# A change to a kernel

A Trainium2 kernel in raw Bass. Each change is traced through the code before it is run; then its result is given, and at the end why.

## The inputs

From the reference program:

~~~python
D_MODEL = 1024
BATCH = 1
SEQ = 1024
DEPTH = 2
CHUNK = 64
N_MIXERS = 2
EPS = 1e-6
RET_HEADS = 4
RET_QK_DIM = D_MODEL // RET_HEADS
RET_V_DIM = 2 * D_MODEL // RET_HEADS
RET_QK_WIDTH = RET_HEADS * RET_QK_DIM
RET_WIDTH = RET_HEADS * RET_V_DIM
ROPE_BASE = 10000.0
ATT_HEADS = 16
ATT_HEAD_DIM = 2 * D_MODEL // ATT_HEADS
ATT_WIDTH = ATT_HEADS * ATT_HEAD_DIM
LEFT_CHUNKS = 8
BAND = (LEFT_CHUNKS + 1) * CHUNK
MAX_REL = 2 * CHUNK
N_RET_LAYERS = (DEPTH + 1) // 2
N_ATT_LAYERS = DEPTH // 2
DEPTH_2 = 1
POOL_WINDOWS = (2, 4, 8, 16)
POOL_WIDTH = D_MODEL // 2
POOL_GROUP = POOL_WIDTH // len(POOL_WINDOWS)
N_HEADS = 8
QK_NOPE = 64
QK_ROPE = 32
QK_HEAD = QK_NOPE + QK_ROPE
V_HEAD = 64
ATTN_WIDTH = N_HEADS * V_HEAD
Q_LORA = D_MODEL // 4
KV_LORA = D_MODEL // 8
MIX_WIDTH = POOL_WIDTH + ATTN_WIDTH
IN_SPLITS = (POOL_WIDTH, POOL_WIDTH, Q_LORA, KV_LORA, QK_ROPE, ATTN_WIDTH)
IN_WIDTH = sum(IN_SPLITS)
ROPE_THETA = 10000.0
Q_BLOCK = 128
def setup_inputs(seed=0):
    out = dict(first_inputs(seed))
    for name, value in second_inputs(seed + 1).items():
        if name != "x":
            out[name + "_2"] = value
    return out
def setup_inputs(seed=0):
    import zlib
    import numpy as np
    out = dict(_drawn_inputs(seed))
    spreads = {}
    factors = {'att_q_g': 8.0,
     'att_k_g': 8.0,
     'att_rel_bias': 2.772,
     'ada_b_2': 6.256,
     'norm_g_2': 6.959,
     'pool_scale_2': 8.0,
     'g_q_lat_2': 8.0,
     'w_uq_2': 5.587,
     'g_kv_lat_2': 8.0,
     'g_qnorm_2': 8.0,
     'g_knorm_2': 8.0}
    for name, (base, spread) in spreads.items():
        noise = np.random.default_rng([zlib.crc32(name.encode()), seed]).standard_normal(out[name].shape)
        drawn = base * np.exp(spread * noise) if base else spread * noise
        out[name] = __import__('jax').numpy.asarray(drawn.astype(out[name].dtype))
    for name, factor in factors.items():
        out[name] = (out[name] * factor).astype(out[name].dtype)
    return out
~~~

## The kernel

This version passes the check below. Parts that the changes do not touch are left out, as marked.

~~~python
from contextlib import ExitStack
import math
import numpy as np
import concourse.bass as bass
from concourse import mybir
F32 = mybir.dt.float32
F32R = mybir.dt.float32r
I32 = mybir.dt.int32
ALU = mybir.AluOpType
ACT = mybir.ActivationFunctionType
AX = mybir.AxisListType
P = 128
D = 1024
S = 1024
NT = S // P
# ... lines 16 to 30 left out
LH, LQK, LNOPE, LROPE, LV = 8, 96, 64, 32, 64
# ... lines 32 to 61 left out
RING = 4
# ... lines 63 to 82 left out
WSLOTS, PRODUCT, OUT, UP = _ring()
# ... lines 84 to 98 left out
def raw_pair(l, p):
    order = (R11, R12, R22, R21)
    j = order[p % 4]
    if l < 2:
        return j, FIRST_BLOCK[l + 1] + 8 * l + p // 4 + 1
    return j, 48 + (1 if p % 4 < 3 else 0) + p // 4 + 1
def build_program(nc, t):
    with ExitStack() as ctx:
# ... lines 107 to 143 left out
        w_hi = place("w_hi", 128, [P, RING, 512], F32R)
        w_lo = place("w_lo", 136, [P, RING, 512], F32R)
# ... lines 146 to 214 left out
        l_t = [[[place(f"l_t{n}{k}{low}", at + 4 * low, [P, NT, P], F32R) for low in range(2)]
                for k, at in enumerate(row)] for n, row in enumerate(((96, 48), (112, 120)))]
        l_p = [place(f"l_p{n}", at, [P, S]) for n, at in enumerate((56, 108, 104))]
        l_pT = [[[place(f"l_pT{low}{n}{c}", at, [P, 4, 2 * P], F32R) for c, at in enumerate(row)]
                 for n, row in enumerate(rows)] for low, rows in enumerate((((144, 148), (152, 156)), ((160, 60), (196, 200))))]
        raw_mix = [place(f"raw_mix{j}", 4 * j, [P, 1024]) for j in range(4)]
        sb("arena", [P, ARENA * 256])
        ld = [sem(f"raw_in{j}") for j in range(5)]
        second_in = sem("second_in")
        w_rounded, w_split, w_used = sem("w_rounded"), sem("w_split"), sem("w_used")
# ... lines 225 to 274 left out
        def out_end(l, c):
            return OUT[l, c] + PAIRS[l] // 2
# ... lines 277 to 325 left out
        def w_source(n):
            kind = WSLOTS[n]
            if kind[0] == "P":
                _, s, i, j = kind
                nw = BLOCKS[s][3]
                if i == 0 and s - 1 in FIRST_BLOCK[0:3]:
                    return second_quad(s)[:, 2 * j:2 * j + 2]
                return raw_quad(SOURCE[i], s)[:, 2 * j:2 * j + 2]
            if kind[0] == "U":
                j, e = (R11, R12, R22)[kind[1] // 2], kind[1] % 2
            else:
                _, l, c, k = kind
                slot = c * (PAIRS[l] // 2) + k
                j, e = raw_pair(l, slot // 2)[0], slot % 2
                if l == 2:
                    return raw_mix[j][:, 512 * e:512 * e + 512]
            return raw[j][:, 512 * e:512 * e + 512]
        def w_ring(ring, n):
            kind = WSLOTS[n]
            if kind[0] == "U":
                if ring is w_lo:
                    return up_lo[kind[1] // 2][:, kind[1] % 2]
                return (w_hi if kind[1] < 4 else w_lo)[:, n % RING]
            if kind[0] == "P":
                nw = BLOCKS[kind[1]][3]
                return ring[:, n % RING].rearrange("p (k n) -> p k n", k=2)[:, :, 0:nw]
            return ring[:, n % RING]
# ... lines 353 to 365 left out
        def o_pair(tensors, l, a, kp):
            if l == 0:
                return tensors[a][:, kp // 2, 2 * (kp % 2):2 * (kp % 2) + 2]
            return tensors[a][:, 2 * kp:2 * kp + 2, :]
# ... lines 370 to 373 left out
        def o_split_count(l, a, kp):
            return O_SPLITS[l] + a * (PAIRS[l] // 4) + kp + 1
# ... lines 376 to 416 left out
        def l_head_half(h, k, c, low):
            return l_t[h % 2][k][low][0:LQK, 4 * c:4 * c + 4]
# ... lines 419 to 428 left out
        def _(sp):
            def load_raw(j, s):
# ... lines 431 to 433 left out
                sp.dma_start(raw_quad(j, s), t["w"][w0:w0 + 4, :, c0:c0 + nw].rearrange("k p n -> p k n"))\
                    .then_inc(ld[j], 16)
            def load_second(l):
                s = FIRST_BLOCK[l] + 1
                if l:
                    sp.wait_ge(w_used, out_end(l - 1, 3))
                nw, w0 = BLOCKS[s][3], BLOCKS[s][0]
                sp.dma_start(second_quad(s), t["w"][w0:w0 + 4, :, 0:nw].rearrange("k p n -> p k n")).then_inc(second_in, 16)
            def load_pair(l, p):
                j, _ = raw_pair(l, p)
                w0 = out_rows(l, p)
                sp.dma_start((raw_mix if l == 2 else raw)[j][:, :].rearrange("p (k n) -> p k n", k=2),
                             t["w"][w0:w0 + 2].rearrange("k p n -> p k n")).then_inc(ld[j], 16)
            def load_up(p):
                j, w0 = (R11, R12, R22)[p], MIX0 + 32 + (4, 0, 2)[p]
                sp.dma_start(raw[j][:, :].rearrange("p (k n) -> p k n", k=2),
                             t["w"][w0:w0 + 2].rearrange("k p n -> p k n")).then_inc(ld[j], 16)
            def next_pair(l, p):
                sp.wait_ge(w_split, OUT[l, 0] + 2 * (p - 4) + 2)
# ... lines 453 to 547 left out
            def out_loads(l, first_of_next):
# ... lines 549 to 565 left out
                if first_of_next is not None:
                    for j, p in ((R11, 4), (R12, 3), (R22, 2), (R21, 1)):
                        sp.wait_ge(w_split, OUT[l, 0] + 2 * (PAIRS[l] - p) + 2)
# ... lines 569 to 621 left out
            def r_after(i):
                sp.wait_ge(w_used, product_end(11, i))
# ... lines 624 to 655 left out
            if LAST > 0:
# ... lines 657 to 672 left out
                def a_after(i):
                    sp.wait_ge(w_used, product_end(27, i))
# ... lines 675 to 692 left out
                for h in range(1, AH):
                    if h + 1 < AH:
                        sp.wait_ge(a_max, NT * h)
                        a_load_bias(h + 1)
                    sp.wait_ge(a_odone, NT * h)
                    if h + 3 < AH:
                        a_load(h + 3)
                        for a in range(2):
                            a_load_g(h + 3, a)
                sp.wait_ge(a_sdone, NT * (AH - 1))
                gate_load(1)
                sp.wait_ge(a_odone, NT * AH)
                out_loads(1, FIRST_BLOCK[2] if LAST > 1 else None)
            if LAST > 1:
                def l_second():
                    in_memory(LAT)
                    sp.dma_start(l_lat[:, :, :], rows_of(LAT).rearrange("(m p) n -> p m n", p=P)).then_inc(l_latin, 16)
                def l_first():
                    in_memory(LU)
                    sp.wait_ge(n_turned, 48)
                    for n in range(4):
                        sp.dma_start(l_u[:, n, PAD:PAD + S], rows_of(LU)[n * P:(n + 1) * P, :]).then_inc(l_uin[n], 16)
                    sp.dma_start(l_pw[:, :, :], t["pool_w"]).then_inc(l_consts, 16)
                    sp.dma_start(l_edge[:, :, :, :], t["edge"]).then_inc(l_consts, 16)
                    sp.dma_start(st[:, 184:192].bitcast(I32), t["pos2"]).then_inc(l_consts, 16)
                    sp.dma_start(qk_rows[:, 0], t["g_qnorm"][LNOPE:].partition_broadcast(P)).then_inc(l_consts, 16)
                    sp.dma_start(qk_rows[:, 1], t["g_knorm"][LNOPE:].partition_broadcast(P)).then_inc(l_consts, 16)
                def l_after(i):
                    sp.wait_ge(w_used, product_end(31, i))
                    if i == 0:
                        sp.dma_start(cos2[:, :, :], t["inv2"].partition_broadcast(P)).then_inc(l_consts, 16)
                    if i == 5:
                        in_memory(LGP)
                        for a in range(2):
                            sp.dma_start(l_o[a][:, 0:4], rows_of(LGP)[:, 512 * a:512 * a + 512].rearrange(
                                "(g p) n -> p g n", p=P)).then_inc(l_gpin, 16)
                    if i == 6:
                        in_memory(LGA)
                        for a in range(2):
                            sp.dma_start(l_o[a][:, 4:8], rows_of(LGA)[:, 512 * a:512 * a + 512].rearrange(
                                "(g p) n -> p g n", p=P)).then_inc(l_gain, 16)
                projections(2, {29: l_first, 30: l_second}, l_after)
                sp.wait_ge(l_hturned, 4 * LH)
                for n in range(4):
                    load_pair(2, n)
                sp.wait_ge(l_odone, NT * LH // 2)
                gate_load(2)
                out_loads(2, None)
            sp.wait_ge(m_st, 16 * (14 if LAST else 9))
            for b in range(4):
                sp.wait_ge(x_saved[b], 16 * (2 * (LAST + 1) + 1))
# ... lines 744 to 750 stand in the diff
                pool.wait_ge(l_sq, NT + L_ROTATED[g][1])
                if g:
                    pool.wait_ge(l_kchain, 5 + NT - DVE_SCALED)
                x1, x2, ((cos1, sin1), (cos2_, sin2_)) = query_parts(g)
                t1, t2 = (l_scratch4[:, n, 0:L_ROTATED[g][1] - L_ROTATED[g][0]] for n in range(2))
                pool.tensor_tensor(t1, x1, sin1, ALU.mult)
                pool.tensor_tensor(t2, x2, sin2_, ALU.mult)
                pool.tensor_tensor(x1, x1, cos1, ALU.mult)
                pool.tensor_tensor(x2, x2, cos2_, ALU.mult).then_inc(l_kchain, 1)
                pool.wait_ge(l_kchain, 4 + 2 * g + NT - DVE_SCALED)
                pool.tensor_tensor(x1, x1, t2, ALU.subtract)
                pool.tensor_tensor(x2, x2, t1, ALU.add).then_inc(l_kchain, 1)
            def key_rotation():
                def chained(ins, n):
                    ins.then_inc(l_kchain, 1)
                    pool.wait_ge(l_kchain, n)
                pool.wait_ge(rope_tables, 4)
                pool.wait_ge(l_consts, 16 * 6)
                pool.wait_ge(l_latin, 16)
                pool.wait_ge(w_split, product_end(31, 3))
                for n in (1, 0):
                    for e in range(2):
                        row = qk_rows[:, n, e * HR:(e + 1) * HR].unsqueeze(1).to_broadcast([P, NT, HR])
                        for c, table in enumerate((cos2, sin2)):
                            ins = pool.tensor_tensor(l_tables_[:, n, e, c], table[:, :, :], row, ALU.mult)
                chained(ins, 1)
                x1, x2 = l_lat[:, :, QLAT + KVLAT:QLAT + KVLAT + HR], l_lat[:, :, QLAT + KVLAT + HR:]
                y1, y2 = l_kr[:, :, 0:HR], l_kr[:, :, HR:]
                (cos1, sin1), (cos2_, sin2_) = [[l_tables_[:, 1, e, c] for c in range(2)] for e in range(2)]
                pool.tensor_tensor(l_fr[:, 0], x1, sin1, ALU.mult)
                pool.tensor_tensor(l_fr[:, 1], x2, sin2_, ALU.mult)
                pool.tensor_tensor(y1, x1, cos1, ALU.mult)
                chained(pool.tensor_tensor(y2, x2, cos2_, ALU.mult), 2)
                pool.tensor_tensor(y1, y1, l_fr[:, 1], ALU.subtract)
                chained(pool.tensor_tensor(y2, y2, l_fr[:, 0], ALU.add), 3)
                pool.wait_ge(w_used, product_end(31, 4))
                pool.tensor_copy(l_k[:, :, :].rearrange("p m (h n) -> p m h n", h=LH)[:, :, :, LNOPE:],
                                 l_kr[:, :, :].unsqueeze(2).to_broadcast([P, NT, LH, LROPE])).then_inc(l_rcopied, 1)
            def l_gate(h, a, scaled):
                tile = l_o[a][l_rows(h), 4 + h // 2].rearrange("p (m n) -> p m n", m=NT)
                pool.wait_ge(l_gain, 32)
                pool.wait_ge(l_added, 2 * h + a + 1)
                pool.wait_ge(l_prob, scaled)
                pool.tensor_tensor(tile, l_half(h), tile, ALU.mult).then_inc(l_gated, 1)
                pool.wait_ge(l_gated, 2 * h + a + 1)
            def a_negative_bias(h):
                pool.wait_ge(a_biasin[h % 2], 16 * (h // 2 + 1))
                pool.tensor_scalar(a_bias[:, h % 2], a_bias[:, h % 2], -1.0, None, ALU.mult).then_inc(a_negated, 1)
            def a_normed(e):
                w = min(a_tile(e)[1] + 1, LEFT + 1) * P
                pool.wait_ge(a_rinv, e + 1)
                pool.tensor_tensor(a_p[:, e % 4, 0:w], a_p[:, e % 4, 0:w],
                                   st[:, 172 + e % 4:173 + e % 4].to_broadcast([P, w]), ALU.mult).then_inc(a_prob, 1)
            end = len(WSLOTS) if LAST == 2 else PRODUCT[FIRST_BLOCK[LAST + 1], 0]
            for n in range(end):
                if LAST > 0 and n == OUT[1, 0]:
                    for h in range(2):
                        a_negative_bias(h)
                    for e in range(AH * NT):
                        a_normed(e)
                        if e // NT and e // NT + 1 < AH and e % NT == 2:
                            a_negative_bias(e // NT + 1)
                        if 14 <= e < 18:
                            low(n + e - 14)
                if LAST == 2 and n == UP[2]:
                    key_rotation()
                if LAST == 2 and n == OUT[2, 0]:
                    pool.wait_ge(l_rcopied, 1)
                    for m in range(DVE_SCALED, NT):
                        pool.wait_ge(l_rr, m + 1)
                        scale_keys(pool, m).then_inc(l_kchain, 1)
                    for g in range(2):
                        queries(g)
                    for e in range(LH * NT):
                        pool.wait_ge(l_rinv, e + 1)
                        pool.tensor_tensor(l_p[e % 3][:, :], l_p[e % 3][:, :],
                                           st[:, 136 + e % 4:137 + e % 4].to_broadcast([P, S]), ALU.mult)\
                            .then_inc(l_prob, 1)
                        h, i = divmod(e, NT)
                        if h and i == 2:
# ... lines 831 to 838 stand in the diff
                if n - OUT[1, 0] not in range(4) and n - OUT[2, 0] not in range(4):
                    low(n)
        @block.tensor
        def _(pe):
            def product(out, a_hi_, a_lo_, b_hi_, b_lo_, first, last):
                pe.matmul(out, a_hi_, b_hi_, start=first, stop=False, skip_group_check=True)
                pe.matmul(out, a_hi_, b_lo_, start=False, stop=False, skip_group_check=True)
                return pe.matmul(out, a_lo_, b_hi_, start=False, stop=last, skip_group_check=True)
            def turn_half(l, a, tiles):
                pe.wait_ge(n_xn, 8 * l + 4 * a + 4)
                for k in tiles:
                    if turn_place(a, k) >= 4:
                        turned_evac(pe, l, a, (k + 4) % 8)
                    elif a:
                        turned_evac(pe, l, 0, k)
                    for b in range(4):
                        rows = x_first if l == 0 and a else xn
                        tr = pe.transpose(ps[:, 4 + k % 4, b * P:(b + 1) * P], rows[:, b, k * P:(k + 1) * P],
                                          ident[:, :])
                    tr.then_inc(n_turned, 1)
            def bank_wait(s, i):
                if s in FIRST_BLOCK[0:3]:
                    if i < 4 and s > 0:
                        pe.wait_ge(ev, evicted(s - 1, "c12"))
                    if i < 2 and s > 0:
                        pe.wait_ge(o_free, 16 * FIRST_BLOCK.index(s) - 4)
                    if i > 3:
                        pe.wait_ge(ev, evicted(s, ("c11", "u2", "c21")[i - 4]))
                    return
                if s - 1 in FIRST_BLOCK[0:3]:
                    if i in (0, 2):
                        pe.wait_ge(m1s_done, s if i == 0 else s + 1)
                    elif i in (1, 3, 4):
                        pe.wait_ge(ev, evicted(s - 1, {1: "u3", 3: "c12", 4: "v"}[i]))
                    else:
                        pe.wait_ge(ev, evicted(s, ("c11", "u2")[i - 5]))
                    return
                if s - 2 in FIRST_BLOCK[0:3] and i < 4:
                    pe.wait_ge(ev, evicted(s - 1, ("c21", "v", "c12", "u3")[i]))
                    if i == 3 and s - 1 in ADA_BLOCKS:
                        pe.wait_ge(m_row, ADA_BLOCKS.index(s - 1) + 1)
                    return
                if i < 4:
                    pe.wait_ge(ev, evicted(s - 1, ("c21", "u2", "c12", "v")[i]))
                if i == 1 and s - 1 in ADA_BLOCKS:
                    pe.wait_ge(m_row, ADA_BLOCKS.index(s - 1) + 1)
                if i == 4:
                    pe.wait_ge(m1s_done, s + 1)
                if i > 4:
                    pe.wait_ge(ev, evicted(s, "c11" if i == 5 else "u3"))
            def block_product(l, s, i):
# ... lines 890 to 893 left out
                for j in range(2):
# ... lines 895 to 898 left out
                    hi, lo = w_ring(w_hi, n), w_ring(w_lo, n)
                    for e in range(2):
# ... lines 901 to 907 left out
                        for b in range(2 if kind == "F" else 4):
                            cut = slice(b * P, (b + 1) * P)
                            if kind == "F":
                                mm = product(out[:, b], hi[:, e, cut], lo[:, e, cut], x_hi[v][:, k], x_lo[v][:, k],
                                             k == 0, k == 3)
                            else:
                                mm = product(out[:, b // 2, b % 2], x_hi[v][:, k, cut], x_lo[v][:, k, cut],
                                             hi[:, e], lo[:, e], k == 0 and b % 2 == 0, k == 3)
                    mm.then_inc(w_used, 1)
# ... lines 917 to 929 left out
            def outputs(l, between):
                half = PAIRS[l] // 2
                for q in range(4):
# ... lines 933 to 938 left out
                    for k, b in order:
                        n = OUT[l, q] + k
# ... lines 941 to 948 left out
                        mm = product(ps[:, 4 * (q % 2) + b], o_tiles(o_hi[l], l, a, k, b),
                                     o_tiles(o_lo[l], l, a, k, b), w_hi[:, n % RING], w_lo[:, n % RING],
                                     k == 0, k == half - 1)
                        if b == 3:
                            mm.then_inc(w_used, 1)
# ... lines 954 to 974 left out
            def a_scores(e):
# ... lines 976 to 982 left out
                hi, low = (k[:, :, :].rearrange("p m n -> p (m n)") for k in (a_khi[h % 4], a_klo[h % 2]))
                for c, end in ((0, 3 * P), (3 * P, width)) if width > 4 * P else ((0, width),):
                    mm = product(psf[:, base + c:base + end], a_qhi[h % 4][:, i], a_qlo[h % 2][:, i],
                                 hi[:, lo + c:lo + end], low[:, lo + c:lo + end], True, True)
# ... lines 987 to 1135 left out
            if LAST > 1:
# ... lines 1137 to 1167 left out
                for u in range(2 * NT):
# ... lines 1169 to 1178 left out
                    for c in range(2):
                        if u < NT:
                            n = UP[c]
                            mm = product(ps[:, bank + c], l_klhi[:, tok], l_kllo[:, tok], w_ring(w_hi, n),
                                         w_ring(w_lo, n), True, True)
                        else:
                            for k in range(2):
                                n = UP[2 + 2 * c + k]
                                mm = product(ps[:, bank + c, 0:384], l_qlhi[:, k, tok], l_qllo[:, k, tok],
                                             w_ring(w_hi, n)[:, 0:384], w_ring(w_lo, n)[:, 0:384], k == 0, k == 1)
                    if u == 2 * NT - 1:
                        mm.then_inc(w_used, 6)
# ... lines 1191 to 1226 left out
                def l_values(pair):
# ... lines 1228 to 1236 left out
                    for n in range(NT):
                        for low in range(2):
                            mm = pe.matmul(out, l_v[:, n, h].rearrange("p e n -> p (e n)"), l_pT[low][pair % 2][n // 4][:, n % 4],
                                           start=(n == 0 and low == 0), stop=(n == NT - 1 and low == 1),
                                           skip_group_check=True)
                    mm.then_inc(l_odone, 1)
                def l_first_outputs(b):
                    for k in range(L_FIRST):
                        pe.wait_ge(w_split, OUT[2, 0] + k + 1)
                        pe.wait_ge(o_split, o_split_count(2, 0, k // 2))
                        mm = product(ps[:, b], o_tiles(o_hi[2], 2, 0, k, b), o_tiles(o_lo[2], 2, 0, k, b),
                                     w_hi[:, (OUT[2, 0] + k) % RING], w_lo[:, (OUT[2, 0] + k) % RING], k == 0, False)
                        if b == 3:
                            mm.then_inc(w_used, 1)
# ... lines 1251 to 1278 left out
        def _(act):
# ... lines 1280 to 1284 left out
            def hi(n):
                kind = WSLOTS[n]
                if kind[0] == "P":
                    _, s, i, j = kind
                    if i == 0 and s - 1 in FIRST_BLOCK[0:3]:
                        if j == 0:
                            act.wait_ge(second_in, 16 * (FIRST_BLOCK.index(s - 1) + 1))
                    elif j == 0 and i in (0, 1, 6):
                        act.wait_ge(ld[SOURCE[i]], 16 * raw_load(SOURCE[i], s))
                    elif j == 0:
                        act.wait_ge(sums_done, 4 * s + {2: 4, 3: 3, 4: 2, 5: 1}[i])
                elif kind[0] == "U":
                    if kind[1] % 2 == 0:
                        act.wait_ge(ld[(R11, R12, R22)[kind[1] // 2]], 16 * 49)
                else:
                    _, l, q, k = kind
                    slot = q * (PAIRS[l] // 2) + k
                    if slot % 2 == 0:
                        j, count = raw_pair(l, slot // 2)
                        act.wait_ge(ld[j], 16 * count)
                if kind[0] == "U":
                    act.wait_ge(w_used, min(n - RING + 1, UP[0]))
                elif n >= RING:
                    act.wait_ge(w_used, n - RING + 1)
                act.activation(w_ring(w_hi, n), w_source(n), ACT.Copy).then_inc(w_rounded, 1)
# ... lines 1310 to 1341 left out
            def o_round_pair(l, a, kp):
                if l == 0:
                    act.wait_ge(r_evac, NT * (kp // 2) + 4 * a + 4)
                    act.wait_ge(r_odone, NT * (3 if a == 0 and kp < 4 else 4))
                    if a:
                        act.wait_ge(r_sready, NT * RH)
                        act.wait_ge(r_turned, NT * RH)
                    for c in range(2):
                        at = 2 * kp + c
                        ins = act.activation(o_hi[0][a][:, at // 4, at % 4], o_raw[0][a][:, at // 4, at % 4], ACT.Identity,
                                             scale=gn_col[:, at:at + 1])
                    ins.then_inc(o_round, 1)
                    return
                elif l == 1:
                    act.wait_ge(a_gated, 4 * kp + 2 + a + 1)
                    if a or kp >= 5:
                        act.wait_ge(a_odone, NT * AH)
                else:
                    act.wait_ge(l_sdone, NT * (LH if a or kp >= 2 else LH - 1))
                    act.wait_ge(l_yready, 8)
                    if kp >= 2:
                        act.wait_ge(l_gated, 2 * (4 * kp - 5) + a + 1)
                act.activation(o_pair(o_hi[l], l, a, kp), o_pair(o_raw[l], l, a, kp), ACT.Copy).then_inc(o_round, 1)
            def m1s_copy(s):
                act.wait_ge(w_used, product_end(s, 0))
# ... lines 1367 to 1377 left out
            def product_slots(s, i):
                for j in range(2):
                    hi(PRODUCT[s, i] + j)
            def first_block(l):
# ... lines 1382 to 1385 left out
                hi(PRODUCT[s, 1])
                if l:
                    stats(l, 1, 3)
                hi(PRODUCT[s, 1] + 1)
# ... lines 1390 to 1396 left out
                hi(PRODUCT[s, 2])
                variant(l, "a22", 1)
                turned(l, 1, 0)
                hi(PRODUCT[s, 2] + 1)
# ... lines 1401 to 1409 left out
            def projections(l, meanwhile=None):
                first_block(l)
                first, end = FIRST_BLOCK[l] + 1, FIRST_BLOCK[l + 1]
                for s in range(first, end):
                    for i in range(7):
# ... lines 1415 to 1421 left out
                        elif l == 2:
                            for n in range(2):
                                hi(UP[n])
# ... lines 1425 to 1445 left out
            def outputs(l):
                half = PAIRS[l] // 2
                for x in range(RING if l < 2 else 2 * L_FIRST, 4 * half):
                    if x % 2 == 0 and O_EARLY[l] + (x - 4) // 2 < half // 2:
                        o_round_pair(l, 0, O_EARLY[l] + (x - 4) // 2)
                    if half <= x < 2 * half and x % 2 == 0:
                        o_round_pair(l, 1, (x - half) // 2)
# ... lines 1453 to 1462 left out
                    hi(OUT[l, 0] + x)
# ... lines 1464 to 1517 left out
            for e in range(RH * NT):
# ... lines 1519 to 1532 left out
                if 4 <= e < 8:
                    hi(OUT[0, 0] + e - 4)
                if 26 <= e < 26 + O_EARLY[0]:
                    o_round_pair(0, 0, e - 26)
            outputs(0)
            if LAST > 0:
# ... lines 1539 to 1569 left out
                for e in range(AH * NT):
# ... lines 1571 to 1576 left out
                    if 10 <= e < 14:
                        hi(OUT[1, 0] + e - 10)
                    if h % 2 == 0 and i == 5 and 4 <= h < 4 + 2 * O_EARLY[1]:
                        o_round_pair(1, 0, h // 2 - 2)
                outputs(1)
            if LAST > 1:
# ... lines 1583 to 1599 left out
                for n in range(2, 6):
                    hi(UP[n])
# ... lines 1602 to 1610 left out
                for u in range(2 * NT):
# ... lines 1612 to 1617 left out
                    if u == 2 * NT - 1:
                        act.wait_ge(w_used, UP[5] + 1)
# ... lines 1620 to 1631 left out
                                       ACT.Copy).then_inc(l_upfree, 1)
                    if u == 0:
                        for c in QUADS:
                            act.wait_ge(stored[c], 16 * 32)
                    if u < NT:
                        act.wait_ge(l_vhi, u + 1)
                    else:
                        act.wait_ge(l_upfree, u - NT + 1)
                    if u >= 2:
                        act.wait_ge(l_sums, 2 + u - 1)
                    if u < NT:
                        act.activation(l_square[u % 2][:, 0:LH * LNOPE].rearrange("p (h n) -> p h n", h=LH),
                                       l_k[:, m].rearrange("p (h n) -> p h n", h=LH)[:, :, 0:LNOPE], ACT.Square)\
                            .then_inc(l_sq, 1)
                    else:
                        act.activation(l_square[u % 2], l_q[:, m], ACT.Square).then_inc(l_sq, 1)
                    if u > 1:
                        l_root(u - 2)
                    if u == 2 * NT - 2:
                        for c in range(2):
                            l_head_turned(0, 1, c)
                l_head_turned(0, 0, 0)
                l_root(2 * NT - 2)
                l_root(2 * NT - 1)
                act.activation(st[:, 176:177], eps[:, 0:1], ACT.Exp)
                def l_exps(e):
                    h, i = divmod(e, NT)
                    act.wait_ge(l_max, e + 1)
                    act.activation(st[:, 132 + e % 4:133 + e % 4], st[:, 128 + e % 4:129 + e % 4], ACT.Copy,
                                   scale=qk_stats[:, 0, i, h:h + 1]).then_inc(l_neg, 1)
                    act.wait_ge(l_neg, e + 1)
                    if e >= 3:
                        act.wait_ge(l_pdone, 2 * (e - 3) + 2)
                    act.activation(l_p[e % 3][:, :], psf[:, (e % 2) * 1024:(e % 2) * 1024 + S], ACT.Exp,
                                   scale=qk_stats[:, 0, i, h:h + 1], bias=st[:, 132 + e % 4:133 + e % 4],
                                   accum_out=st[:, 136 + e % 4:137 + e % 4]).then_inc(l_exp, 1)
                def l_prob_turned(e):
                    for c in range(2):
                        act.wait_ge(l_pdone, 2 * e + c + 1)
                        if e >= 4:
                            act.wait_ge(l_odone, e // 2 - 1)
                        act.activation(l_pT[0][e // 2 % 2][c][:, :, e % 2 * P:e % 2 * P + P],
                                       ps[:, 4 + c].rearrange("p (m n) -> p m n", m=4), ACT.Copy).then_inc(l_phi, 1)
                def l_other_half(h, a):
                    act.wait_ge(l_odone, 4 * h + 2 * a + 2)
                    if h or a:
                        act.wait_ge(l_gated, 2 * h + a)
                    act.activation(l_half(h), ps[l_rows(h + 1), 6 + a].rearrange("p (m n) -> p m n", m=NT), ACT.Copy)\
                        .then_inc(l_half_ok, 1)
                l_exps(0)
                l_exps(1)
                for e in range(LH * NT):
# ... lines 1684 to 1691 stand in the diff
                        l_head_turned(h + 1, *L_HALVES[i])
                    l_prob_turned(e)
                    if e == 0:
# ... lines 1695 to 1705 stand in the diff
                    hi(OUT[2, 0] + k)
                l_other_half(LH - 1, 1)
                outputs(2)
        @block.vector
        def _(dve):
            links = [0]
            def link(ins):
                links[0] += 1
                ins.then_inc(chain, 1)
                dve.wait_ge(chain, links[0])
            def normalized(l, a, b):
                e = 8 * l + 4 * a + b
                r = n_st[:, 1, l, 4 * a + b:4 * a + b + 1]
                src = x_first if l == 0 and a else x_in
                dve.wait_ge(n_root, e + 1)
                link(dve.reciprocal(r, r))
                dst = x_first if l == 0 and a else xn
                dve.tensor_scalar(dst[:, b], src[:, b], r, None, ALU.mult).then_inc(n_xn, 1)
            def turned(l, a, k):
                dve.wait_ge(n_turned, 8 * half_of(l, a) + turn_place(a, k) + 1)
                dst = x_raw[("a11", "a12", "a21", "a22")[2 * a + k // 4]]
                dve.tensor_scalar(dst[:, k % 4], ps[:, 4 + k % 4], cols[:, l, 1, k:k + 1], cols[:, l, 0, k:k + 1],
                                  ALU.mult, ALU.add).then_inc(n_dve, 1)
            def variant_low(l, v, c):
                dve.wait_ge(x_round, split_count(l, v, c))
                sl = slice(2 * c, 2 * c + 2)
                dve.tensor_tensor(x_lo[v][:, sl], x_raw[v][:, sl], x_hi[v][:, sl].bitcast(F32), ALU.subtract)\
                    .then_inc(x_split, 1)
            def operand_sum(l, v, c):
                left, op, right = {"s1": ("a21", ALU.add, "a22"), "s2": ("s1", ALU.subtract, "a11"),
                                   "s3": ("a11", ALU.subtract, "a21"), "s4": ("a12", ALU.subtract, "s2")}[v]
                sl = slice(2 * c, 2 * c + 2)
                if v == "s1":
                    for k in (2 * c, 2 * c + 1, 2 * c + 4, 2 * c + 5):
                        turned_evac(dve, l, 1, k)
                else:
                    dve.wait_ge(x_sums, sum_count(l, v, c) - 1)
                dve.tensor_tensor(x_raw[v][:, sl], x_raw[left][:, sl], x_raw[right][:, sl], op).then_inc(x_sums, 1)
            def weight_sum(s, n):
                dst, left, right = WEIGHT_SUMS[n]
                dve.wait_ge(sums_done, 4 * s + n)
                if n == 0:
                    dve.wait_ge(ld[R11], 16 * raw_load(R11, s))
                    dve.wait_ge(ld[R12], 16 * raw_load(R12, s))
                    if s:
                        dve.wait_ge(w_split, product_end(s - 1, 5))
                if n == 1:
                    dve.wait_ge(ld[R22], 16 * raw_load(R22, s))
                if n == 2:
                    dve.wait_ge(w_split, product_end(s, 0))
                if n == 3:
# ... lines 1757 to 1759 left out
            def evict(s, what):
# ... lines 1761 to 1764 left out
                dve.wait_ge(w_used, product_end(s, i))
# ... lines 1766 to 1876 left out
            def output_tile(l, q, b):
# ... lines 1878 to 1880 left out
                if b == 3:
                    dve.wait_ge(w_used, out_end(l, q))
# ... lines 1883 to 1893 left out
            def o_split_pair(l, a, kp):
                dve.wait_ge(o_round, o_split_count(l, a, kp))
                if l == 0:
                    for c in range(2):
                        at = 2 * kp + c
                        ins = dve.scalar_tensor_tensor(
                            o_lo[0][a][:, at // 4, at % 4], o_raw[0][a][:, at // 4, at % 4], gn_col[:, at:at + 1],
                            o_hi[0][a][:, at // 4, at % 4].bitcast(F32), ALU.mult, ALU.subtract)
                    ins.then_inc(o_split, 1)
                    return
                dve.tensor_tensor(o_pair(o_lo[l], l, a, kp), o_pair(o_raw[l], l, a, kp),
                                  o_pair(o_hi[l], l, a, kp).bitcast(F32), ALU.subtract).then_inc(o_split, 1)
            def outputs(l):
# ... lines 1907 to 1912 left out
                for kp in range(O_EARLY[l], half):
                    o_split_pair(l, 0, kp)
                for b in range(4):
                    output_tile(l, 0, b)
                for kp in range(half):
                    o_split_pair(l, 1, kp)
# ... lines 1919 to 2072 left out
            for e in range(RH * NT):
# ... lines 2074 to 2087 left out
                if 26 <= e < 26 + O_EARLY[0]:
                    o_split_pair(0, 0, e - 26)
            r_gate(RH * NT - 1)
            outputs(0)
            if LAST > 0:
# ... lines 2093 to 2136 left out
                for e in range(AH * NT):
# ... lines 2138 to 2146 left out
                    if h % 2 == 1 and i == 3 and 5 <= h < 5 + 2 * O_EARLY[1]:
                        o_split_pair(1, 0, (h - 5) // 2)
# ... lines 2149 to 2151 left out
            if LAST > 1:
# ... lines 2153 to 2223 left out
                def lat_low(n):
                    dve.wait_ge(l_lhi, n + 1)
                    high, low = (l_qlhi[:, n - 1], l_qllo[:, n - 1]) if n else (l_klhi[:, :], l_kllo[:, :])
                    dve.scalar_tensor_tensor(low, psf[:, n * 1024:(n + 1) * 1024],
# ... lines 2228 to 2286 left out
                        dve.wait_ge(l_rcopied, 1)
                    if u == 2 * NT - 1:
                        for c in range(2):
                            l_head_low(0, 1, c)
                        l_head_low(0, 0, 0)
                    qk_sums(u)
                    if u > 1:
                        one_over(u - 2)
                dve.wait_ge(l_rr, 2 * NT - 2)
                def l_maxima(e):
                    h, i = divmod(e, NT)
                    dve.wait_ge(l_sdone, e + 1)
                    dve.tensor_reduce(st[:, 128 + e % 4:129 + e % 4], psf[:, (e % 2) * 1024:(e % 2) * 1024 + S],
                                      AX.X, ALU.max, negate=True).then_inc(l_max, 1)
                def l_inverse(e):
                    dve.wait_ge(l_exp, e + 1)
                    r = st[:, 136 + e % 4:137 + e % 4]
                    dve.reciprocal(r, r).then_inc(l_rinv, 1)
                def l_prob_low(e):
                    for c in range(2):
                        dve.wait_ge(l_phi, 2 * e + c + 1)
                        high, low = (l_pT[n][e // 2 % 2][c][:, :, e % 2 * P:e % 2 * P + P] for n in range(2))
                        dve.tensor_tensor(low, ps[:, 4 + c].rearrange("p (m n) -> p m n", m=4), high.bitcast(F32),
                                          ALU.subtract).then_inc(l_pevac, 1)
                def l_add(h, a):
                    dve.wait_ge(l_odone, 4 * h + 2 * a + 2)
                    dve.wait_ge(l_half_ok, 2 * h + a + 1)
                    dve.tensor_tensor(l_half(h), ps[l_rows(h), 6 + a].rearrange("p (m n) -> p m n", m=NT), l_half(h),
                                      ALU.add).then_inc(l_added, 1)
                for e in range(2):
                    l_maxima(e)
                for e in range(2):
                    l_inverse(e)
                    q_rope(e)
                one_over(2 * NT - 2)
                one_over(2 * NT - 1)
                dve.wait_ge(l_rr, 2 * NT)
                for e in range(LH * NT):
                    h, i = divmod(e, NT)
                    if h and i == 1:
                        l_add(h - 1, 1)
                    if i == 5:
                        l_add(h, 0)
                    if e + 2 < LH * NT:
                        l_maxima(e + 2)
                    if h + 1 < LH and i in L_HALVES:
                        l_head_low(h + 1, *L_HALVES[i])
                    l_prob_low(e)
                    if e == 0:
                        l_head_low(0, 0, 1)
                    if e + 2 < LH * NT:
# ... lines 2338 to 2347 stand in the diff
    f = {k: np.asarray(v) for k, v in inputs.items()}
    w = []
    def slots(m):
        w.extend(m.reshape(-1, P, 512))
    def halves(m):
        slots(m[:, :512])
        slots(m[:, 512:])
    wi, wo = f["ret_w_in"][0], f["ret_w_out"][0]
    for h in range(4):
        slots(wi[:, 2048 + 512 * h:2560 + 512 * h])
        slots(np.concatenate([wi[:, 256 * h:256 * h + 256], wi[:, 1024 + 256 * h:1280 + 256 * h]], 1))
        slots(wi[:, 4096 + 512 * h:4608 + 512 * h])
        halves(wo[512 * h:512 * h + 512])
    wi, wo = f["att_w_in"][0], f["att_w_out"][0]
    for g in range(4):
        for part in (2, 0, 1, 3):
            slots(wi[:, 2048 * part + 512 * g:2048 * part + 512 * g + 512])
        halves(wo[512 * g:512 * g + 512])
    wi = f["w_in_2"][0]
    slots(np.pad(wi[:, 1024:1440], ((0, 0), (0, 96))))
    slots(wi[:, 0:512])
    slots(wi[:, 512:1024])
    slots(wi[:, 1440:1952])
    uq = f["w_uq_2"][0]
    for c in range(2):
        slots(np.pad(uq[:, 384 * c:384 * c + 384], ((0, 0), (0, 128))))
    uk = f["w_ukv_2"][0]
    slots(uk[:, :512])
    slots(uk[:, 512:])
    w.extend([np.zeros((P, 512), np.float32)] * 2)
    halves(f["w_out_2"][0])
    w = np.stack(w)
    assert w.shape[0] == SLOTS, w.shape
    aw = np.concatenate([f["ada_w"], f["ada_w_2"]])
    ab = np.concatenate([f["ada_b"], f["ada_b_2"]])
    aw = aw.reshape(3, KD, P, PIECES, 512).transpose(0, 3, 2, 1, 4).reshape(18, P, KD, 512)
    bias = np.concatenate([ab.reshape(18, 1, 1, 512), np.zeros((18, P - 1, 1, 512), np.float32)], 1)
    ada = np.concatenate([aw, bias], 2)
    c1, c2 = f["c"].reshape(KD, P).T, f["c_2"].reshape(KD, P).T
    cond = np.stack([c1, c1, c1, c2, c2], 1)
    i = np.arange(0, 256, 2, dtype=np.float32)
    inv = (1.0 / (np.float32(10000.0) ** (i / np.float32(256.0)))).astype(np.float32)
    col = lambda v: v.reshape(-1, P).T
    nope = [np.concatenate([f[n][0, :LNOPE], np.ones(P - LNOPE, np.float32)])[:, None]
            for n in ("g_qnorm_2", "g_knorm_2")]
    gains = np.concatenate([col(f["att_q_g"]), col(f["att_k_g"]), col(inv), col(f["pool_scale_2"]),
                            col(f["g_q_lat_2"]), col(f["g_kv_lat_2"]), *nope, np.zeros((P, 4), np.float32)], 1)
    lg = np.log(1.0 - 2.0 ** (-5.0 - np.arange(4)))
    j, q = np.arange(P)[:, None], np.arange(P)[None, :]
    far = np.stack([q - j + P * n for n in range(NT - 1, 0, -1)])
    near = np.abs(q - j)[None]
# ... lines 2399 to 2432 left out
~~~

## The check

Each version is built for the chip and then run in the instruction-level simulator with its race detector on. The run must end, and the outputs must be finite and agree with the reference within bounds. A version can fail by a data race, a semaphore race, a deadlock, NaN or inf, wrong values, a read of memory that it has not written, or a refusal by the build. The simulator fills memory that was never written with NaN and refuses most reads of bytes that still belong to an earlier tile.

## Change 1, to the kernel above

~~~diff
--- before.py
+++ after.py
@@ -744,7 +744,7 @@
         @block.gpsimd
         def _(pool):
             def low(n):
-                pool.wait_ge(w_rounded, n + 1)
+                pool.wait_ge(w_rounded, OUT[2, 0] + RING if n in range(OUT[2, 0], OUT[2, 0] + RING) else n + 1)
                 pool.tensor_tensor(w_ring(w_lo, n), w_source(n), w_ring(w_hi, n).bitcast(F32), ALU.subtract)\
                     .then_inc(w_split, 1)
             def queries(g):
@@ -831,8 +831,10 @@
                             l_gate(h - 1, 1, e + 1)
                         if i == 6:
                             l_gate(h, 0, e + 1)
-                        if 58 <= e < 62:
-                            low(n + e - 58)
+                        if 59 <= e < 62:
+                            low(n + e - 59)
+                        if e == 60:
+                            low(n + 3)
                 if LAST == 2 and n == OUT[2, 0] + 6:
                     pool.wait_ge(w_split, OUT[2, 0] + 6)
                     l_gate(LH - 1, 1, LH * NT)
@@ -1684,8 +1686,6 @@
                     h, i = divmod(e, NT)
                     if h and i == 1:
                         l_other_half(h - 1, 1)
-                        if h == LH - 1:
-                            hi(OUT[2, 0])
                     if i == 5:
                         l_other_half(h, 0)
                     if h + 1 < LH and i in L_HALVES:
@@ -1695,11 +1695,11 @@
                         l_head_turned(0, 0, 1)
                     if e + 2 < LH * NT:
                         l_exps(e + 2)
-                    if 57 <= e < 60:
-                        hi(OUT[2, 0] + e - 56)
-                    if e in (55, 56):
-                        o_round_pair(2, 0, e - 55)
-                    if e == LH * NT - 2:
+                    if e in (58, 59):
+                        hi(OUT[2, 0] + e - 58)
+                    if e in (55, 57):
+                        o_round_pair(2, 0, (e - 55) // 2)
+                    if e == LH * NT - 1:
                         for kp in (2, 3):
                             o_round_pair(2, 0, kp)
                 for k in range(L_FIRST, 2 * L_FIRST):
@@ -2338,10 +2338,15 @@
                         l_inverse(e + 2)
                     if e in (56, 58):
                         o_split_pair(2, 0, (e - 56) // 2)
-                    if e == LH * NT - 2:
-                        for kp in (2, 3):
-                            o_split_pair(2, 0, kp)
+                    if e in (57, 59):
+                        n = OUT[2, 0] + 2 + (e - 57) // 2
+                        j, count = raw_pair(2, 1)
+                        dve.wait_ge(ld[j], 16 * count)
+                        dve.wait_ge(w_used, n - RING + 1)
+                        dve.tensor_copy(w_ring(w_hi, n), w_source(n)).then_inc(w_rounded, 1)
                 l_add(LH - 1, 1)
+                for kp in (2, 3):
+                    o_split_pair(2, 0, kp)
                 outputs(2)
 SCRATCH = {"sg": (512, 1024)}
 def lay_out(inputs):
~~~

### Trace

1. The diff in order.
- Pool `low(n)`: for the four slots `OUT[2,0]`..`+3`, the `w_rounded` wait becomes `OUT[2,0] + RING`.
- Pool softmax loop: `low` calls at e = 58..61 become e = 59, 60, 61 for slots +0, +1, +2, with an extra `low(n + 3)` at e = 60. This touches `w_lo` and `w_split`.
- Act: `hi(OUT[2, 0])` at i == 1 of the last head is removed.
- Act: slots +0 and +1 are rounded at e = 58, 59. `o_round_pair` for kp 0, 1 runs at e = 55, 57, and for kp 2, 3 at e = 63.
- Vector: slots +2 and +3 are copied into `w_hi` at e = 57, 59, incrementing `w_rounded`. `o_split_pair` for kp 2, 3 moves after `l_add(LH - 1, 1)`.
Below, B stands for `OUT[2,0]`.

2. Does `w_rounded` with two producers allow an ambiguous wait? Act gives two increments (slots +0, +1) and vector two (+2, +3). All four `low` calls wait for B+4, the full sum, so each sees all four writes. Earlier waits (at most B) belong to slots before B. Vector increments only after `dve.wait_ge(w_used, n - RING + 1)`, which is B-1 for slot +2. `w_used` passes through `mm.then_inc(w_used, 6)` at the end of the up products, after their split weights were consumed. The next act increment, slot +4, waits `w_used` B+1, which needs PE to have passed `w_split` B+1, hence pool to have passed B+4. The count is sound.

3. Is the source loaded for the vector copies? Slots +2 and +3 have slot//2 = 1. `raw_pair(2, 1)` gives R12 and count 48+1+0+1 = 50. Vector waits `ld[R12]` at 800 both times. The refill of that buffer, pair 5, waits `w_split` at B + 2*(5-4) + 2 = B+4, after every `low`, so the buffer is not overwritten early. Pair 4 waits B+2, which lies behind `w_rounded` B+4.

4. Is the destination free and the operand legal? `w_hi[:, n % RING]` for +2 shares its index with `UP[4]`, and +3 with `UP[5]`; `w_ring` puts those two in `w_lo`, while `UP[0]` and `UP[1]` used these `w_hi` places. The jump of six covers them all. An fp32 SBUF source copied to a float32r SBUF tile is the same kind of output vector already writes in `o_split_pair`. The Trainium skill does not say how float32r rounding differs by engine; the printed code gives no refusal.

5. Do the new waits close a cycle? Pool at e = 59 first does its multiply (`l_prob` 60), then stops for B+4. Act at e = 59 needs transposes of 59, which need `l_prob` 60, already given; then `l_exps(61)`, then `hi(B+1)`. Vector at e = 59 needs `l_phi` 120, `l_exp` 62 and its own copy waits. `l_maxima(61)` stands before `l_prob_low(59)`, and the turned bank of 59 must be evacuated before transposes of 60, so scores 61 cannot depend on pool's e = 60. Pool resumes.

6. The moved output operands. Vector's kp 1 split at e = 58 needs act's rounding at e = 57. Act at 57 needs `l_max` 60, made at vector's e = 57. Act's kp 3 at e = 63 needs `l_gated` 2*(12-5)+0+1 = 15, pool's `l_gate(7, 0)` at e = 62, which needs `l_added` 15 from vector's e = 61 and `l_half_ok` 15 from act's e = 61. Both precede e = 63. Splits of kp 2, 3 now follow `l_add(7, 1)`, which needs `l_half_ok` 16. Act reaches that after `hi` of slots +4.. on `w_used`, fed by first outputs that read only kp 0 and 1 (`o_split_count(2, 0, k // 2)`, taking L_FIRST as 4, as act's slot ranges imply). No cycle.

7. Pool's `low` sequence by hand:
- e = 59: `low(B+0)`, `w_split` B+1.
- e = 60: e-59 = 1, so `low(B+1)`, `w_split` B+2; then `if e == 60: low(n + 3)`, `w_split` B+3.
- e = 61: multiply for row 61, then `low(B+2)`, `w_split` B+4.
Slot +3 is thus split before slot +2. What does a waiter for B+3 understand? In `l_first_outputs`, PE does `pe.wait_ge(w_split, OUT[2, 0] + k + 1)` and then reads `w_lo[:, (OUT[2, 0] + k) % RING]`. For k = 2 it waits B+3 and reads the place of slot +2. That value is reached by `low(B+3)`, while the place still holds `UP[4]`'s rounded weight or is being written by pool. The B+4 wait comes only at k = 3, after the k = 2 matmuls.

8. Could another wait order that read? `o_split` for kp 1 comes from vector's e = 58, before pool's e = 61. Bank 0 belongs to scores 62, freed by `l_exps(62)` in act's e = 60; that needs nothing from pool's e = 61. Transposes of row 61 wait for `l_prob` 62, the multiply standing before `low(B+2)` on pool. Of the waits on `l_prob`, only one for 63 or later would place the split first. The calls of `l_first_outputs` are in left-out lines, so their position is not certain. The function takes one bank b at a time, which suits calls interleaved with the last rows, as soon as banks 0 and 1 become free, before transposes of row 62. In that place nothing orders PE's read with pool's write.

9. The next-pair loads checked in step 3 wait for B+2 or B+4, which the swap leaves correct. `w_split` B+6 before `l_gate(LH - 1, 1, ...)` also keeps its meaning. Only the B+3 waiter is deceived.

10. Weighing: the two-producer `w_rounded` closes through B+4, and deadlock closes by steps 5 and 6. The out-of-order `low(n + 3)` breaks the meaning of `w_split` B+3, leaving PE's read of `w_lo` slot +2 unordered against pool's write. The race detector is expected to report that before any value comparison. The remaining doubt is the unseen call place of the first outputs.

Verdict before the run: it fails with a data race (chance of passing: 14 in 100).

### Result

The version failed with a data race.

~~~text
RaceCondition: Single-core race (core 0)
READ(w_lo) without proper synchronization with prior op WRITE(w_lo) which is Pool instruction #842, but this READ is only synchronized with Pool instructions through #841.
Prior Instruction I-3258 :  PL TensorTensor wait:S[w_rounded]>=586 out=[dt.float32r@w_lo_set:[[2048, 128], [1, 512]]] in=[dt.float32@raw_mix1_set:[[1024, 128], [1, 512]], dt.float32@w_hi_set:[[2048, 128], [1, 512]]] op=AluOpType.subtract  update:S[w_split]++1
Current Instruction I-19621 :  PE Matmult out=[dt.float32@ps_set:[[4096, 128], [1, 512]]] in=[dt.float32r@w_lo_set:[[2048, 128], [1, 512]], dt.float32r@l_ohi0_set+1024:[[4096, 128], [1, 128]]] start_tensor_calc=False stop_tensor_calc=False tile_size=(128, 128) tile_position=(0, 0) 
~~~

## Trying a fix

Step 7 found this: 586 is `OUT[2, 0] + RING`, so B is 582. Pool #842 is `low(B+2)`, writing offset 0 of `w_lo` (584 % 4) from `raw_mix1`. `low(n + 3)` already raised `w_split` to B+3, so PE's k = 2 wait passed early.

~~~diff
--- before.py
+++ after.py
@@ -832,8 +832,8 @@
                         if i == 6:
                             l_gate(h, 0, e + 1)
-                        if 59 <= e < 62:
+                        if 59 <= e < 61:
                             low(n + e - 59)
-                        if e == 60:
-                            low(n + 3)
+                        if e in (60, 61):
+                            low(n + e - 58)
                 if LAST == 2 and n == OUT[2, 0] + 6:
                     pool.wait_ge(w_split, OUT[2, 0] + 6)
~~~

Pool now issues +0 at 59, +1 and +2 at 60, +3 at 61, so `w_split` B+k+1 again means slot +k. Each count is reached at the same row as before, so no wait becomes later. Both tail slots wait for `w_rounded` B+4 as before. The remaining risk is a fault the race hid in the moved roundings and splits or in left-out lines. Chance of passing: 90 in 100.

The patched version passed the check.

The pass confirms the cure: with slots +0 to +3 split in slot order, `w_split` B+3 is no longer reached before slot +2 is split, though the patched version was not run on a chip. No wait is added; the same number of `low` calls stands at each row. The two-producer `w_rounded`, the vector copies and the moved roundings and splits all stay. No other printed place splits out of order.

## Why change 1 failed

A wait for a count orders only what the increments up to that count cover, so waiting for `OUT[2, 0] + k + 1` protects slot k only if slot k is among the first k + 1 of these slots that Pool splits; slot order ensures that for every k. The rule comes from the code's own wait. Before the change, `low(n + e - 58)` at e = 58 to 61 kept that order. A chip would be harmed too: by the Trainium skill's overview, "The Big Picture", engines synchronise only through semaphores, so PE could multiply by old or partly written content.

The trace in hindsight. The forecast before the run was right. Step 7 decided it, by counting `w_split` through e = 59 to 61 and setting B+3 against the wait at k = 2. Step 8 found no other order but rested on the left-out call place of `l_first_outputs`; the message settles that doubt, since PE is covered only through the Pool instruction before the write. Step 6 took L_FIRST as 4 from act's ranges, which the message neither needs nor contradicts. The patched version keeps the two-producer `w_rounded`, the vector copies and the moved `o_split_pair` calls, so the closings in steps 2 to 6 agree with its pass in the simulator.

To carry over. When a change reorders the instructions that increment one counting semaphore, list which items each count now covers and compare them with what every wait on that semaphore relies on.
